# A change to a kernel

A Trainium2 kernel in raw Bass. Each change is traced through the code before it is run; then its result is given, and at the end why.

## The inputs

From the reference program:

~~~python
D_MODEL = 1024
BATCH = 1
SEQ = 512
DEPTH = 2
N_MIXERS = 2
N_CONV_LAYERS = (DEPTH + 1) // 2
N_SGU_LAYERS = DEPTH // 2
CONV_WIDTH = 3
SGU_WIDTH = 2 * D_MODEL
SGU_HEADS = 8
SGU_HEAD_DIM = SGU_WIDTH // SGU_HEADS
CHUNK = 128
N_EXPERTS = 16
N_GROUPS = 4
EXPERTS_PER_GROUP = N_EXPERTS // N_GROUPS
TOP_K = 2
EXPERT_FF = D_MODEL // 2
DEEPNORM_ALPHA = (2 * DEPTH) ** 0.25
DEEPNORM_BETA = (8 * DEPTH) ** -0.25
LN_EPS = 1e-5
kernel_name = 'hybrid_conv_sgu_grouped_moe_deepnorm'
_drawn_inputs = setup_inputs
def setup_inputs(seed: int = 0) -> dict:
    key = jax.random.key(seed)
    ks = jax.random.split(key, 20)
    f32 = jnp.float32
    D, E, F = D_MODEL, N_EXPERTS, EXPERT_FF
    nrm = lambda k, shape, scale: jax.random.normal(k, shape, f32) * scale
    return {
        'x': nrm(ks[0], (BATCH, SEQ, D), 1.0),
        'a_w_in': nrm(ks[1], (N_CONV_LAYERS, D, 3 * D), D ** -0.5),
        'a_conv_w': nrm(ks[2], (N_CONV_LAYERS, CONV_WIDTH, D), CONV_WIDTH ** -0.5),
        'a_w_out': nrm(ks[3], (N_CONV_LAYERS, D, D), D ** -0.5 * DEEPNORM_BETA),
        'b_w_in': nrm(ks[4], (N_SGU_LAYERS, D, 2 * SGU_WIDTH), D ** -0.5),
        'b_ln_g': 1.0 + nrm(ks[5], (N_SGU_LAYERS, SGU_WIDTH), 0.02),
        'b_ln_b': nrm(ks[6], (N_SGU_LAYERS, SGU_WIDTH), 0.02),
        'b_ws': nrm(ks[7], (N_SGU_LAYERS, SGU_HEADS, CHUNK, CHUNK), CHUNK ** -0.5),
        'b_bs': 1.0 + nrm(ks[8], (N_SGU_LAYERS, SGU_HEADS, CHUNK), 0.1),
        'b_w_out': nrm(ks[9], (N_SGU_LAYERS, SGU_WIDTH, D), SGU_WIDTH ** -0.5 * DEEPNORM_BETA),
        'router_w': nrm(ks[10], (D, E), D ** -0.5),
        'router_bias': nrm(ks[11], (E,), 0.01),
        'moe_w_gate': nrm(ks[12], (DEPTH, E, D, F), D ** -0.5),
        'moe_w_up': nrm(ks[13], (DEPTH, E, D, F), D ** -0.5),
        'moe_w_down': nrm(ks[14], (DEPTH, E, F, D), F ** -0.5 * DEEPNORM_BETA),
        'ln_mix_g': 1.0 + nrm(ks[15], (DEPTH, D), 0.02),
        'ln_mix_b': nrm(ks[16], (DEPTH, D), 0.02),
        'ln_ffn_g': 1.0 + nrm(ks[17], (DEPTH, D), 0.02),
        'ln_ffn_b': nrm(ks[18], (DEPTH, D), 0.02),
    }
def setup_inputs(seed=0):
    import zlib
    import numpy as np
    out = dict(_drawn_inputs(seed))
    spreads = {}
    factors = {'b_ln_g': 3.956, 'b_ln_b': 5.588}
    for name, (base, spread) in spreads.items():
        noise = np.random.default_rng([zlib.crc32(name.encode()), seed]).standard_normal(out[name].shape)
        drawn = base * np.exp(spread * noise) if base else spread * noise
        out[name] = __import__('jax').numpy.asarray(drawn.astype(out[name].dtype))
    for name, factor in factors.items():
        out[name] = (out[name] * factor).astype(out[name].dtype)
    return out
~~~

## The kernel

This version passes the check below. Parts that the changes do not touch are left out, as marked.

~~~python
import concourse.bass as bass
from concourse import mybir
from contextlib import ExitStack
F32 = mybir.dt.float32
F32R = mybir.dt.float32r
BF16 = mybir.dt.bfloat16
I32 = mybir.dt.int32
ALU = mybir.AluOpType
ACT = mybir.ActivationFunctionType
AX = mybir.AxisListType
P = 128
D = 1024
S = 512
NT = S // P
KD = D // P
BANK = 512
E = 16
# ... lines 18 to 20 left out
F = 512
KF = F // P
SGU = 2048
NC = SGU // P
H = 8
ALPHA = 4.0 ** 0.25
EPS = 1e-5
KB = 1024
UN = 1024
RING = 8
N_CONV = 3 * KD
CRING = 6
OUT0 = N_CONV
# ... lines 34 to 42 stand in the diff
    return MOE[layer] + (0 if e == 0 else GU + EU * (e - 1))
def dn0(layer, e):
    return MOE[layer] + (GU + EU * e + GU if e < E - 1 else GU + EU * e)
def slot_of(n):
    return n % CRING if n < N_CONV else (n + CRING - N_CONV % RING) % RING
MORE = 4
RAW_ORDER = [slot_of(MOE[0] + k) for k in range(RING)] + [RING + k for k in range(MORE)]
def layer_of(n):
    return next((l for l in (0, 1) if MOE[l] <= n < MOE[l] + E * EU), None)
def raw_slot(n):
    return slot_of(n) if layer_of(n) is None else RAW_ORDER[(n - MOE[layer_of(n)]) % len(RAW_ORDER)]
# ... lines 54 to 73 left out
class Chain:
    def __init__(self, eng, sem):
        self.eng, self.sem, self.n, self.i, self.per = eng, sem, 0, 0, 0
    def post(self, ins):
        ins.then_inc(self.sem, 1)
        self.n += 1
    def sync(self):
        self.eng.wait_ge(self.sem, self.n if isinstance(self.i, int) else self.i * self.per + self.n)
    def step(self, ins):
        self.post(ins)
        self.sync()
# ... lines 85 to 89 left out
def plus(c, i, k=2):
    return k * i + c if isinstance(i, int) else i * k + c
def is_zero(n):
    return isinstance(n, int) and n == 0
def hybrid_decoder(nc, x, x_t, w_dense0, w_moe, w_dense1, conv_w, router_w, router_bias,
                   w_s, b_s, v_gain, v_bias, ln_par, out):
    ctx = ExitStack()
    with ctx:
        base = -(-nc.sbuf_base // 64) * 64
        top = [base]
        def place(name, shape, dt, offset=None):
            size = 2 if dt == BF16 else 4
            for d in shape[1:]:
                size *= d
            if offset is None:
                offset = top[0]
                top[0] += -(-size // 32) * 32
                assert top[0] <= nc.sbuf_usable_end, (name, top[0], nc.sbuf_usable_end)
            else:
                offset += zone
            return nc.alloc_sbuf_tensor_at(name, shape, dt, offset=offset)
        raw = place("raw", [P, RING, UN], F32)
        hi = place("hi", [P, RING, UN], F32R)
        lo = place("lo", [P, RING, UN], F32R)
        zone = top[0]
        top[0] += 96 * KB
        X = place("X", [P, NT, D], F32, 80 * KB)
        xT_hi = place("xT_hi", [P, KD, S], F32R, 0)
        xT_lo = place("xT_lo", [P, KD, S], F32R, 16 * KB)
        xT_raw = place("xT_raw", [P, KD, S], F32, 32 * KB)
        bz_hi = place("bz_hi", [P, KD, S], F32R, 32 * KB)
        bz_lo = place("bz_lo", [P, KD, S], F32R, 48 * KB)
# ... lines 122 to 129 stand in the diff
        mix_par = [place(f"mix_par{l}", [P, 2, D], F32, o) for l, o in ((0, 72 * KB), (1, 48 * KB))]
        ffn_par = [place(f"ffn_par{l}", [P, 2, D], F32, o) for l, o in ((0, 72 * KB), (1, 40 * KB))]
        raw_more = [place(f"raw_more{l}", [P, MORE, UN], F32, o) for l, o in ((0, 40 * KB), (1, 64 * KB))]
        xg = place("xg", [P, 2, D], F32, 8 * KB)
        xgT_hi = place("xgT_hi", [P, KD, P], F32R, 16 * KB)
        xgT_lo = place("xgT_lo", [P, KD, P], F32R, 20 * KB)
        sgate = place("sgate", [P, F], F32, 24 * KB)
        hid = place("hid", [P, F], F32, 26 * KB)
        hT_hi = place("hT_hi", [P, KF, P], F32R, 28 * KB)
        hT_lo = place("hT_lo", [P, KF, P], F32R, 30 * KB)
        hT_last = [place(f"hT_last_{part}", [P, KF, P], F32R, o) for part, o in (("hi", 16 * KB), ("lo", 20 * KB))]
        y = place("y", [P, 2, D], F32, 32 * KB)
        w_over = [place(f"w_over{l}", [P, 2, 2 * UN], F32, o) for l, o in ((0, 40 * KB), (1, 48 * KB))]
# ... lines 143 to 162 left out
        ws_sum = place("ws_sum", [P, H, P], F32)
        bsb_at = top[0] - zone
        bsb = place("bsb", [P, H, P], F32)
        vg = place("vg", [P, NC], F32)
        vb = place("vb", [P, NC], F32)
# ... lines 168 to 178 left out
        v_offset = nc.alloc_sbuf_tensor_at("v_offset", [P, P], F32, offset=score_at)
        v_parts = nc.alloc_sbuf_tensor_at("v_parts", [P, NT, 4, 6], F32, offset=score_at)
# ... lines 181 to 218 left out
        ps = ctx.enter_context(nc.psum_tensor("ps", [P, 8, BANK], F32))
# ... lines 220 to 224 left out
        raw_in = [sem(f"raw_in{s}") for s in range((RING + MORE) // 2)]
        hi_ready = sem("hi_ready")
        lo_ready = sem("lo_ready")
        unit_used = sem("unit_used")
# ... lines 229 to 238 left out
        xt_lo = sem("xt_lo")
# ... lines 240 to 264 left out
        xmid_out = sem("xmid_out")
# ... lines 266 to 286 left out
        u_copied = sem("u_copied")
        v_ready = sem("v_ready")
        v_copied = sem("v_copied")
# ... lines 290 to 295 left out
        v_normed = sem("v_normed")
        v_normed_a = sem("v_normed_a")
        sg_ready = sem("sg_ready")
        sg_taken = sem("sg_taken")
        g_hi_ready = sem("g_hi_ready")
        g_lo_ready = sem("g_lo_ready")
# ... lines 302 to 304 left out
        def wait_lo(eng, n, step=0, i=0):
            eng.wait_ge(lo_ready, at(LO, n, step, i))
# ... lines 307 to 313 left out
        def split_hi(act, n, step=0, i=0):
            s = slot_of(n)
            if n % 2 == 0:
                act.wait_ge(raw_in[raw_slot(n) // 2], at(PAIRS, n, step, i) * 16)
            if BEFORE[n] is not None:
                act.wait_ge(unit_used, at(INDEX, BEFORE[n], step, i) + 1)
            nc.scalar.activation(hi[:, s, :], flat(raw_units(n)), ACT.Copy).then_inc(hi_ready, 1)
        def split_lo(eng, n, step=0, i=0):
            s = slot_of(n)
            eng.wait_ge(hi_ready, at(INDEX, n, step, i) + 1)
            eng.tensor_tensor(lo[:, s, :], flat(raw_units(n)), hi[:, s, :], ALU.subtract).then_inc(lo_ready, 1)
        def passes(out_, a_hi, a_lo, b_hi, b_lo, first, last):
            nc.tensor.matmul(out_, a_hi, b_hi, start=first, stop=False)
# ... lines 327 to 344 stand in the diff
        def rows_by_slot(chain, layer):
            by = scr[layer]["by_slot"]
            chain.step(nc.vector.scalar_tensor_tensor(out=by[:, :, 0], in0=by[:, :, 2], scalar=no_row[:, 1:2],
                                                      in1=by[:, :, 0], op0=ALU.mult, op1=ALU.add))
            return nc.vector.scalar_tensor_tensor(out=idx[:, :], in0=by[:, :, 0], scalar=no_row[:, 0:1],
                                                  in1=by[:, :, 1], op0=ALU.add, op1=ALU.add)
        def gates_of_slots(chain, layer):
            by = scr[layer]["by_slot"]
            chain.step(nc.vector.tensor_tensor(by[:, :, 4], by[:, :, 4], by[:, :, 5], ALU.add))
            return nc.vector.tensor_tensor(slot_gate[:, :], by[:, :, 4], by[:, :, 6], ALU.add)
        def out_rows(chain, layer):
            by = scr[layer]["by_slot"]
            chain.step(nc.vector.scalar_tensor_tensor(out=by[:, :, 0], in0=by[:, :, 3], scalar=float(S), in1=idx[:, :],
# ... lines 358 to 390 left out
        def overflow_pool(pool, layer, spare):
# ... lines 392 to 419 left out
            for turn in range(1, TILES):
                with pool.If(load > T * turn):
                    pool.wait_ge(xgT_ready, E * (layer + 1))
                    pool.wait_ge(o.idx, turn)
                    pool.wait_ge(lo_ready, LO[MOE[layer] + E * EU - 1])
# ... lines 425 to 429 left out
        def overflow_dve(dve, layer):
            o, load = over[layer], heavy(dve, layer)
            chain = Chain(dve, o.dve)
            for turn in range(1, TILES):
                q0 = E * (turn - 1)
                with dve.If(load > T * turn):
# ... lines 436 to 453 left out
                    with dve.Fori(0, E) as e:
                        dve.wait_ge(o.silu, e + (q0 + 1))
                        nc.vector.tensor_tensor(hid[0:T, :], sgate[0:T, :], ps[0:T, 1, :], ALU.mult).then_inc(o.hid, 1)
# ... lines 457 to 479 left out
        def overflow_pe(pe, layer, sum_by_slot):
            o, load = over[layer], heavy(pe, layer)
            def expert(turn, e):
# ... lines 483 to 489 left out
                for k in range(EP):
# ... lines 491 to 500 left out
                    for u in range(2):
                        r = 2 * k + u
                        for h in range(2):
                            cols = slice(u * UN + h * BANK, u * UN + (h + 1) * BANK)
# ... lines 505 to 522 left out
        def _(sp):
            def pair_of(w, c, i, k=2):
                j = plus(c, i, k)
                return w[j if isinstance(j, int) else sp.snap(j)]
            def load_pair(n, src, step=0, i=0):
                if raw_slot(n) >= RING and n - MOE[layer_of(n)] < len(RAW_ORDER):
                    sp.wait_ge(unit_used, MOE[layer_of(n)])
                if RAW_BEFORE[n] is not None:
                    wait_lo(sp, RAW_BEFORE[n] + 1, step, i)
                sp.dma_start(flat(raw_units(n, 2)), src).then_inc(raw_in[raw_slot(n) // 2], 16)
# ... lines 533 to 545 left out
            def experts(layer):
# ... lines 547 to 563 left out
                for k in range(DN // 2):
                    load_pair(dn0(layer, E - 1) + 2 * k, w_moe[layer, E - 1, GU // 2 + k, :, :])
            def sums(layer):
                sp.wait_ge(over_done, layer + 1)
                sp.wait_ge(lo_ready, LO[MOE[layer] + E * EU - 1])
                sp.wait_ge(y_out[0], 16 * 8 * (layer + 1))
                sp.wait_ge(y_out[1], 16 * (8 * layer + 7))
                for t in range(NT):
                    sp.dma_start(Y[layer][0][:, t, :], y_rows[layer][t * P:(t + 1) * P, :]).then_inc(first_in[t], 16)
                sp.wait_ge(y_out[1], 16 * 8 * (layer + 1))
                for t in range(NT):
                    sp.dma_start(Y[layer][1][:, t, :], y_rows[layer][S + t * P:S + (t + 1) * P, :]) \
# ... lines 576 to 586 stand in the diff
        def _(pool):
            chain = Chain(pool, pool_step)
            spare = pool.alloc_register("spare")
            for t_, v_ in ((eps, EPS), (ones_b, 1.0), (ones_f, 1.0), (warm, 1.0)):
                chain.post(nc.gpsimd.memset(t_[:, :], v_))
            chain.step(nc.gpsimd.memset(ch[:, 0:2], 0.0))
            chain.post(nc.gpsimd.affine_select(out=ident[:, :], in_=ones_f[:, :], compare_op=ALU.is_equal, fill=0.0,
                                               base=0, pattern=[[-1, P]], channel_multiplier=1))
            chain.post(nc.gpsimd.affine_select(out=tri[:, :], in_=ones_b[:, :], compare_op=ALU.is_ge, fill=0.0,
                                               base=0, pattern=[[1, P]], channel_multiplier=-1))
            chain.post(nc.gpsimd.affine_select(out=earlier[:, :, :],
# ... lines 598 to 616 left out
            def fetch(layer, c, i=0):
                e, b, n = plus(c, i), c % 2, plus(c + E * layer, i)
                if c + E * layer >= 2:
                    pool.wait_ge(xgT_ready, n - 1)
                    pool.wait_ge(xg_in[b], plus(16 * ((c + E * layer) // 2), i, 16))
# ... lines 622 to 651 left out
            pool.dma_start(bsb[:, :, :].rearrange("p h i -> p (h i)"), b_s.partition_broadcast(P)).then_inc(bs_in, 16)
            experts(1)
            overflow_pool(pool, 1, spare)
            for t in range(NT - 1):
                pool.wait_ge(scaled, t + 1)
                pool.wait_ge(par_in, 32 * 4)
                nc.gpsimd.tensor_tensor(X[:, t, :], X[:, t, :], ffn_par[1][:, 1, :], ALU.add).then_inc(normed_p, 1)
        @block.scalar
        def _(act):
# ... lines 661 to 663 left out
            def preload(func):
                preloads.step(nc.scalar.activation(warm[:, :], eps[:, :], func))
# ... lines 666 to 668 left out
            for c in range(4):
                act.wait_ge(xt_in[c], 16)
                copy(xT_hi[:, 2 * c:2 * c + 2, :], xT_raw[:, 2 * c:2 * c + 2, :]).then_inc(xt_hi, 1)
# ... lines 672 to 675 left out
            act.dma_start(ws_sum[:, :, :], w_s).then_inc(ws_in, 16)
# ... lines 677 to 679 left out
            def conv_tile(c, i, ahead):
# ... lines 681 to 683 left out
                act.wait_ge(unit_used, plus(3 * c + 3, i, 6))
# ... lines 685 to 689 left out
                copy(tile_of(bz_hi, j), z[:, :]).then_inc(bz_hi_ready, 1)
# ... lines 691 to 704 left out
            def root(q, t):
                act.wait_ge(var_ready, q + 1)
                nc.scalar.activation(std[:, t:t + 1], mv[:, t, 1:2], ACT.Sqrt, bias=eps[:, :]).then_inc(std_ready, 1)
# ... lines 708 to 753 left out
            def experts(layer):
                m0 = E * layer
                def x_hi(c, i=0):
                    act.wait_ge(xgT_ready, plus(c + m0 + 1, i))
                    copy(xgT_hi[:, :, 0:T], slots(ps[:, 5:7, :])).then_inc(xgT_hi_ready, 1)
                def silu(c, step=0, i=0):
                    act.wait_ge(unit_used, at(INDEX, gu0(layer, c) + GU - 1, step, i) + 1)
                    if c + m0:
                        act.wait_ge(hid_ready, plus(c + m0, i))
                    nc.scalar.activation(sgate[0:T, :], ps[0:T, 0, :], ACT.Silu).then_inc(silu_ready, 1)
                def h_hi(c, i=0, dst=hT_hi):
                    act.wait_ge(hT_ready, plus(c + m0 + 1, i))
                    copy(dst[:, :, 0:T], slots(ps[:, 4:5, :])).then_inc(hT_hi_ready, 1)
                def y_copy(c, step=0, i=0, bank=2):
                    act.wait_ge(unit_used, at(INDEX, dn0(layer, c) + DN - 1, step, i) + 1)
                    e = plus(c, i)
                    if c + m0 >= 2:
                        act.wait_ge(y_out[c % 2], plus(16 * ((c + m0) // 2), i, 16))
# ... lines 772 to 776 left out
                def turn(e, i=0):
# ... lines 778 to 783 left out
                    for k in range(GU - 1, EU):
                        split_hi(act, n0 + k, step, i)
                    y_copy(e, step, i)
                    h_hi(e + 1, i)
                def last_turns():
                    n0 = dn0(layer, E - 2)
                    for k in range(2 * DN - 1):
                        split_hi(act, n0 + k)
                    silu(E - 1)
                    split_hi(act, n0 + 2 * DN - 1)
                    h_hi(E - 1, dst=hT_last[0])
# ... lines 795 to 801 stand in the diff
                residual(layer, 3)
                params(layer, 1, ffn_par[layer])
                for k in range(GU - 1):
                    split_hi(act, gu0(layer, 1) + k)
                silu(0)
                x_hi(1)
                split_hi(act, gu0(layer, 1) + GU - 1)
                h_hi(0)
                turn(0)
                turn(1)
                with act.Fori(0, 6) as i:
                    turn(2, i)
                    turn(3, i)
# ... lines 815 to 821 stand in the diff
                else:
                    act.wait_ge(normed, 4 + t + 1 if layer == 0 else 8 + 4 + 1)
                if layer == 1:
                    act.dma_start(out[t * P:(t + 1) * P, :], X[:, t, :]).then_inc(out_done, 16)
                    return
                act.dma_start(x_mid[t * P:(t + 1) * P, :], X[:, t, :]).then_inc(xmid_out, 16)
                for h in range(2):
                    act.wait_ge(tr_ready, TR_FFN + 2 * t + h + 1)
                    copy(xT_hi[:, 4 * h:4 * h + 4, t * P:(t + 1) * P],
                         ps[:, TRF[t] + h, :].rearrange("p (k s) -> p k s", k=4)).then_inc(xt_hi, 1)
            def combine(layer):
                preload(ACT.Sqrt)
                nc.scalar.activation(warm[:, :], eps[:, :], ACT.Copy).then_inc(over_done, 1)
                root(8 * layer + 4, 0)
                def scale(t):
# ... lines 837 to 849 stand in the diff
                        scale(t - 1)
                    for t in range(NT):
                        finish(1, t)
            params(0, 0, mix_par[0])
            norm_and_route(0)
            experts(0)
# ... lines 856 to 879 stand in the diff
            act.wait_ge(v_stats, 2)
            for js in V_PARTS:
# ... lines 882 to 894 stand in the diff
            norm_and_route(1)
            experts(1)
            overflow_act(act, 1)
            combine(1)
            act.wait_ge(out_done, 16 * NT)
        @block.vector
        def _(dve):
            chain = Chain(dve, dve_step)
            def own_lo(n, step=0, i=0):
                split_lo(dve, n, step, i)
            for c in range(4):
                dve.wait_ge(xt_hi, c + 1)
                nc.vector.tensor_tensor(xT_lo[:, 2 * c:2 * c + 2, :], xT_raw[:, 2 * c:2 * c + 2, :],
                                        xT_hi[:, 2 * c:2 * c + 2, :], ALU.subtract).then_inc(xt_lo, 1)
# ... lines 909 to 914 left out
            dve.wait_ge(xt_lo, 4)
            def conv_tile(c, i, ahead):
# ... lines 917 to 929 left out
                nc.vector.tensor_tensor(z[:, :], z[:, :], ps[:, bank, :], ALU.mult).then_inc(bz_ready, 1)
# ... lines 931 to 949 left out
            def norm(q, t, par, n_par, last_step=True):
# ... lines 951 to 959 left out
                nc.vector.scalar_tensor_tensor(out=X[:, t, :], in0=X[:, t, :], scalar=rstd[:, t:t + 1],
                                               in1=par[:, 1, :], op0=ALU.mult, op1=ALU.add).then_inc(normed, 1)
            def mix_norm(layer, t):
                if t < NT - 1:
                    dve.wait_ge(mix_ready, (NT - 1) * layer + t + 1)
                else:
                    dve.wait_ge(unit_used, gu0(layer, 0))
                if layer == 0:
                    dve.wait_ge(x_in, 16)
                    b = (6, 0)[t % 2]
                    cols, src = slice(0, D), ps[:, b:b + 2, :].rearrange("p b n -> p (b n)")
                else:
                    cols, src = slice(BANK, D), ps[:, 4 + t, :]
                nc.vector.scalar_tensor_tensor(out=X[:, t, cols], in0=X[:, t, cols], scalar=ALPHA, in1=src,
                                               op0=ALU.mult, op1=ALU.add).then_inc(mix_taken, 1)
# ... lines 975 to 1051 left out
            def experts(layer):
                m0 = E * layer
                def x_lo(c, i=0):
                    dve.wait_ge(xgT_hi_ready, plus(c + m0 + 1, i))
                    nc.vector.tensor_tensor(xgT_lo[:, :, 0:T], slots(ps[:, 5:7, :]), xgT_hi[:, :, 0:T], ALU.subtract) \
                             .then_inc(xgT_lo_ready, 1)
                def hidden(c, i=0):
                    dve.wait_ge(silu_ready, plus(c + m0 + 1, i))
                    if c + m0:
                        dve.wait_ge(hT_ready, plus(c + m0, i))
                    nc.vector.tensor_tensor(hid[0:T, :], sgate[0:T, :], ps[0:T, 1, :], ALU.mult).then_inc(hid_ready, 1)
                def h_lo(c, i=0, parts=(hT_hi, hT_lo)):
                    dve.wait_ge(hT_hi_ready, plus(c + m0 + 1, i))
                    nc.vector.tensor_tensor(parts[1][:, :, 0:T], slots(ps[:, 4:5, :]), parts[0][:, :, 0:T], ALU.subtract) \
                             .then_inc(hT_lo_ready, 1)
                def turn(e, i=0, gates=False):
# ... lines 1068 to 1074 left out
                    x_lo(e + 2, i)
                    for k in range(GU - 1, EU):
                        own_lo(n0 + k, step, i)
                    h_lo(e + 1, i)
                def last_turns():
                    n0 = dn0(layer, E - 2)
                    for k in range(2 * DN - 1):
                        own_lo(n0 + k)
                    hidden(E - 1)
                    own_lo(n0 + 2 * DN - 1)
# ... lines 1085 to 1091 stand in the diff
                    own_lo(gu0(layer, 1) + k)
                hidden(0)
                x_lo(1)
                own_lo(gu0(layer, 1) + GU - 1)
                h_lo(0)
                turn(0, gates=True)
                turn(1)
                with dve.Fori(0, 6) as i:
                    turn(2, i)
                    turn(3, i)
# ... lines 1102 to 1108 stand in the diff
                        dve.wait_ge(xt_hi, 4 + 2 * t + h + 1)
                        dst = slice(4 * h, 4 * h + 4), slice(t * P, (t + 1) * P)
                        nc.vector.tensor_tensor(xT_lo[:, dst[0], dst[1]],
                                                ps[:, TRF[t] + h, :].rearrange("p (k s) -> p k s", k=4),
                                                xT_hi[:, dst[0], dst[1]], ALU.subtract).then_inc(xt_lo, 1)
                for t in range(NT):
                    dve.wait_ge(first_in[t], 16 * (layer + 1))
                    chain.post(nc.vector.tensor_tensor(X[:, t, :], X[:, t, :], Y[layer][0][:, t, :], ALU.add))
                def first(t):
                    dve.wait_ge(second_in[t], 16 * (layer + 1))
                    chain.sync()
                    chain.step(nc.vector.tensor_tensor(X[:, t, :], X[:, t, :], Y[layer][1][:, t, :], ALU.add))
                    moments(8 * layer + 4 + t, t)
                def second(t):
                    norm(8 * layer + 4 + t, t, ffn_par[layer], 2 + 2 * layer, last_step=layer == 0 or t == NT - 1)
                first(0)
                if layer == 1:
                    first(1)
                    for t in range(NT):
                        second(t)
# ... lines 1129 to 1159 stand in the diff
                if t < NT - 1:
                    chain.post(ins)
            ins.then_inc(v_stats, 1)
            dve.wait_ge(v_root, 1)
            chain.step(nc.vector.reciprocal(rstd[:, :], std[:, :]))
            nc.vector.scalar_tensor_tensor(out=nmr[:, :], in0=mv[:, :, 0], scalar=-1.0, in1=rstd[:, :],
                                           op0=ALU.mult, op1=ALU.mult).then_inc(v_stats, 1)
            for js in V_PARTS:
                for t in (0, 1):
                    nc.vector.tensor_scalar(V[:, js, t, :], V[:, js, t, :], mv[:, t, 0:1], rstd[:, t:t + 1],
# ... lines 1170 to 1182 stand in the diff
                                               in1=v_offset[:, None, :].to_broadcast([P, NT, P]),
                                               op0=ALU.mult, op1=ALU.add).then_inc(sg_taken, 1)
# ... lines 1185 to 1196 stand in the diff
            for t in range(NT):
                nc.vector.scalar_tensor_tensor(out=X[:, t, 0:BANK], in0=X[:, t, 0:BANK], scalar=ALPHA, in1=ps[:, t, :],
                                               op0=ALU.mult, op1=ALU.add).then_inc(nh0_taken, 1)
            dve.wait_ge(nh0_taken, NT)
            norm_and_route(1)
# ... lines 1202 to 1205 left out
        def _(pe):
            def conv_tile(c, i=0):
                j = plus(c, i)
                if c >= 2:
                    pe.wait_ge(bz_ready, j - 1)
                for g in range(3):
# ... lines 1212 to 1214 left out
                    for k in range(KD):
                        if c == 0 and g == 0 and k % 2 == 0:
                            pe.wait_ge(xt_lo, k // 2 + 1)
# ... lines 1218 to 1220 left out
                    ins.then_inc(unit_used, 1)
# ... lines 1222 to 1237 left out
            def mix(layer, t, between):
# ... lines 1239 to 1242 left out
                tok = slice(t * P, (t + 1) * P)
                for m, (k, h, n) in enumerate(steps):
                    s = slot_of(n)
                    if layer == 0:
# ... lines 1247 to 1249 left out
                        if t == 1 and m == 0:
                            pe.wait_ge(bz_ready, KD)
# ... lines 1252 to 1254 left out
                        cols, bank = slice(h * BANK, (h + 1) * BANK), (6, 0)[t % 2] + h
                        last_of_unit = h == 1
                        first, last = k == 0, k == KD - 1
                    else:
# ... lines 1259 to 1261 left out
                        cols, bank = slice((k % 2) * BANK, (k % 2 + 1) * BANK), 4 + t
                        last_of_unit = k % 2 == 1
                        first, last = k == 0, k == NC - 1
                    ins = passes(ps[:, bank, :], a_hi, a_lo, hi[:, s, cols], lo[:, s, cols], first, last)
                    if t == NT - 1 and last_of_unit:
                        ins.then_inc(unit_used, 1)
# ... lines 1268 to 1326 left out
            def experts(layer):
                m0 = E * layer
                def turn_x(c, i=0):
                    pe.wait_ge(xg_in[c % 2], plus(16 * ((c + m0) // 2 + 1), i, 16))
                    if c + m0:
                        pe.wait_ge(xgT_lo_ready, plus(c + m0, i))
# ... lines 1333 to 1336 left out
                def gate_up(c, step=0, i=0):
                    pe.wait_ge(xgT_lo_ready, plus(c + m0 + 1, i))
                    if c + m0:
                        pe.wait_ge(hid_ready, plus(c + m0, i))
                    for k in range(GU):
# ... lines 1342 to 1344 left out
                        for h in range(2):
                            cols = slice(h * F, (h + 1) * F)
                            ins = passes(ps[0:T, h, :], xgT_hi[:, k, 0:T], xgT_lo[:, k, 0:T], hi[:, s, cols], lo[:, s, cols],
                                         k == 0, k == GU - 1)
                        ins.then_inc(unit_used, 1)
                def turn_h(c, i=0):
                    pe.wait_ge(hid_ready, plus(c + m0 + 1, i))
                    if c + m0:
                        pe.wait_ge(hT_lo_ready, plus(c + m0, i))
# ... lines 1354 to 1357 left out
                def down(c, step=0, i=0, units=range(DN), bank=2, parts=(hT_hi, hT_lo)):
                    pe.wait_ge(hT_lo_ready, plus(c + m0 + 1, i))
                    if c + m0 and bank == 2:
                        pe.wait_ge(y_copied, plus(c + m0, i))
                    for k in units:
# ... lines 1363 to 1365 left out
                        for h in range(2):
                            cols = slice(h * BANK, (h + 1) * BANK)
                            ins = passes(ps[0:T, bank + h, :], parts[0][:, k, 0:T], parts[1][:, k, 0:T], hi[:, s, cols], lo[:, s, cols],
                                         k == 0, k == DN - 1)
                        ins.then_inc(unit_used, 1)
# ... lines 1371 to 1384 left out
                with pe.Fori(0, 6) as i:
# ... lines 1386 to 1392 left out
                down(E - 1, bank=5, parts=hT_last)
            mix_and_route(0)
            experts(0)
            overflow_pe(pe, 0, sum_by_slot)
            def turned(t):
# ... lines 1398 to 1454 stand in the diff
                for kk in range(2):
                    k = 2 * m + kk
                    pe.wait_ge(g_lo_ready, k + 1)
                    for t in range(NT):
                        tok, cols = slice(t * P, (t + 1) * P), slice(kk * BANK, (kk + 1) * BANK)
                        a_hi, a_lo = (part[:, tok] for part in gated(k))
# ... lines 1461 to 1468 stand in the diff
            overflow_pe(pe, 1, sum_by_slot)
def _pairs(units):
    n = units.shape[0] // 2
    return units.reshape(n, 2, P, UN).transpose(0, 2, 1, 3).reshape(n, P, 2 * UN)
def kernel(**inputs):
    import numpy as np
    from concourse import bacc
    from concourse.bass_utils import run_bass_kernel_spmd
    a = {k: np.asarray(v) for k, v in inputs.items()}
    x = a["x"][0]
    cols = lambda w: w.reshape(KD, P, -1, P).transpose(2, 1, 0, 3).reshape(-1, P, UN)
    conv_in = cols(a["a_w_in"][0]).reshape(3, KD, P, UN).transpose(1, 0, 2, 3).reshape(N_CONV, P, UN)
    w_dense0 = _pairs(np.concatenate([conv_in, a["a_w_out"][0].reshape(KD, P, UN)]))
# ... lines 1482 to 1488 stand in the diff
    w_moe = np.concatenate([gate_up, down], axis=2).transpose(0, 1, 2, 4, 3, 5).reshape(2, E, EU // 2, P, 2 * UN)
    data = {
        "x": x,
        "x_t": x.T.reshape(4, 2, P, S).transpose(0, 2, 1, 3).reshape(4, P, 2 * S),
        "w_dense0": w_dense0,
        "w_moe": w_moe,
        "w_dense1": w_dense1,
        "conv_w": a["a_conv_w"][0].reshape(3, KD, P).transpose(2, 1, 0),
        "router_w": a["router_w"].reshape(KD, P, E).transpose(1, 0, 2),
# ... lines 1498 to 1514 left out
~~~

## The check

Each version is built for the chip and then run in the instruction-level simulator with its race detector on. The run must end, and the outputs must be finite and agree with the reference within bounds. A version can fail by a data race, a semaphore race, a deadlock, NaN or inf, wrong values, a read of memory that it has not written, or a refusal by the build. The simulator fills memory that was never written with NaN and refuses most reads of bytes that still belong to an earlier tile.

## Change 1, to the kernel above

~~~diff
--- before.py
+++ after.py
@@ -34,9 +34,9 @@
 GU, DN = KD, KF
 EU = GU + DN
 MOE = [OUT0 + KD, 0]
-U0 = MOE[0] + E * EU
-V0 = U0 + NC
-SO0 = V0 + 16
+V0 = MOE[0] + E * EU
+U0 = V0 + 16
+SO0 = U0 + NC
 MOE[1] = SO0 + 16
 UNITS = MOE[1] + E * EU
 def gu0(layer, e):
@@ -122,8 +122,8 @@
         cgate = place("cgate", [P, S], F32, 64 * KB)
         ch = place("ch", [P, 2 + S], F32, 66 * KB)
         z = place("z", [P, S], F32, 69 * KB)
-        U = place("U", [P, NC, S], F32, 32 * KB)
-        V = place("V", [P, NC, NT, P], F32, 64 * KB)
+        V = place("V", [P, NC, NT, P], F32, 32 * KB)
+        U = place("U", [P, NC, S], F32, 64 * KB)
         g2_hi = place("g2_hi", [P, NC // 2, S], F32R, 32 * KB)
         g2_lo = place("g2_lo", [P, NC // 2, S], F32R, 64 * KB)
         xTt = [place(f"xTt{l}", [P, KD, P], F32, o) for l, o in ((0, 8 * KB), (1, 56 * KB))]
@@ -327,18 +327,19 @@
             nc.tensor.matmul(out_, a_hi, b_lo, start=False, stop=False)
             return nc.tensor.matmul(out_, a_lo, b_hi, start=False, stop=last)
         TRB = (2, 0)
-        TRF = (2, 4, 2, 2)
+        TRF = (2, 4, 2, 4)
         LGB = (4, 2)
         IDB = (5, 3)
         V_PARTS = (slice(0, 4), slice(4, NC))
-        UB = (0, 1, 4, 5, 6, 7, 2, 3)
+        VB = ((0, 6, 0, 6), (2, 4, 2, 4))
+        LAG = 3
         TR_MIX, TR_FFN = (0, 4 * NT), 2 * NT
         def tile_of(t, j):
             return t[:, j, :] if isinstance(j, int) else t[:, bass.ds(j, 1), :].rearrange("p a s -> p (a s)")
         def gated(j):
             if j < NC // 2:
-                return xT_hi[:, j, :], xT_lo[:, j, :]
-            return g2_hi[:, j - NC // 2, :], g2_lo[:, j - NC // 2, :]
+                return g2_hi[:, j, :], g2_lo[:, j, :]
+            return xT_hi[:, j - NC // 2, :], xT_lo[:, j - NC // 2, :]
         def slots_hot(eng, out_, pos, t):
             return eng.tensor_tensor(out_[:, :, :], iota_s[:, None, :].to_broadcast([P, E, P]),
                                      pos[:, t, :, None].to_broadcast([P, E, P]), ALU.is_equal)
@@ -576,11 +577,11 @@
                       .then_inc(second_in[t], 16)
             experts(0)
             for k in range(4):
-                load_pair(U0 + 2 * k, w_dense1[k, :, :])
+                load_pair(V0 + 2 * k, w_dense1[k, :, :])
             sums(0)
             with sp.Fori(0, 5) as i:
                 for m in range(4):
-                    load_pair(U0 + 8 + 2 * m, pair_of(w_dense1, 4 + m, i, 4), RING, i)
+                    load_pair(V0 + 8 + 2 * m, pair_of(w_dense1, 4 + m, i, 4), RING, i)
             experts(1)
             sums(1)
         @block.gpsimd
@@ -795,7 +796,7 @@
                     y_copy(E - 2)
                     if layer == 0:
                         for k in range(4):
-                            split_hi(act, U0 + k)
+                            split_hi(act, V0 + k)
                     y_copy(E - 1, bank=5)
                 preload(ACT.Silu)
                 x_hi(0)
@@ -815,7 +816,7 @@
                 last_turns()
                 if layer == 0:
                     for k in range(4):
-                        split_hi(act, U0 + 4 + k)
+                        split_hi(act, V0 + 4 + k)
             def finish(layer, t):
                 if layer == 1 and t < NT - 1:
                     act.wait_ge(normed_p, t + 1)
@@ -837,13 +838,10 @@
                     act.wait_ge(rooted, t + 1)
                     nc.scalar.activation(X[:, t, :], X[:, t, :], ACT.Copy, scale=rstd[:, t:t + 1]).then_inc(scaled, 1)
                 if layer == 0:
-                    root(5, 1)
-                    finish(0, 0)
-                    finish(0, 1)
-                    root(6, 2)
-                    root(7, 3)
-                    finish(0, 2)
-                    finish(0, 3)
+                    for t in range(1, NT):
+                        root(4 + t, t)
+                        finish(0, t - 1)
+                    finish(0, NT - 1)
                 else:
                     for t in range(1, NT):
                         root(8 + 4 + t, t)
@@ -856,24 +854,22 @@
             overflow_act(act, 0)
             combine(0)
             preload(ACT.Gelu)
-            with act.Fori(0, 2) as i:
-                for a in range(8):
-                    act.wait_ge(unit_used, plus(U0 + a + 1, i, 8))
-                    nc.scalar.activation(tile_of(U, plus(a, i, 8)), ps[:, UB[a], :], ACT.Gelu).then_inc(u_copied, 1)
-                    split_hi(act, U0 + 8 + a, RING, i)
-            act.wait_ge(xmid_out, 16 * NT)
-            for nb in range(4):
+            def v_copy(half, t, b):
+                nb = 2 * half + b
+                if t < NT - 1:
+                    act.wait_ge(v_ready, 2 * (NT - 1) * half + 2 * t + b + 1)
+                else:
+                    act.wait_ge(unit_used, V0 + 8 * half + 4 * b + 4)
+                nc.scalar.activation(V[:, 4 * nb:4 * nb + 4, t, :],
+                                     ps[:, VB[half][t] + b, :].rearrange("p (j c) -> p j c", j=4),
+                                     ACT.Gelu).then_inc(v_copied, 1)
+            for half in range(2):
                 for t in range(NT):
-                    if t < NT - 1:
-                        act.wait_ge(v_ready, (NT - 1) * nb + t + 1)
-                    else:
-                        act.wait_ge(unit_used, V0 + 4 * nb + 4)
-                    nc.scalar.activation(V[:, 4 * nb:4 * nb + 4, t, :],
-                                         ps[:, (nb % 2) * 4 + t, :].rearrange("p (j c) -> p j c", j=4),
-                                         ACT.Gelu).then_inc(v_copied, 1)
-                if nb < 3:
-                    for k in range(4):
-                        split_hi(act, V0 + 8 + 4 * nb + k)
+                    for b in range(2):
+                        if t == NT - 1:
+                            for k in range(4):
+                                split_hi(act, V0 + 8 + 8 * half + 4 * b + k)
+                        v_copy(half, t, b)
             preload(ACT.Sqrt)
             act.wait_ge(v_stats, 1)
             nc.scalar.activation(std[:, :], mv[:, :, 1], ACT.Sqrt, bias=eps[:, :]).then_inc(v_root, 1)
@@ -882,13 +878,23 @@
                 for t in (2, 3):
                     nc.scalar.activation(V[:, js, t, :], V[:, js, t, :], ACT.Identity, scale=rstd[:, t:t + 1],
                                          bias=nmr[:, t:t + 1]).then_inc(v_normed_a, 1)
-            for j in range(NC):
+            def g_hi(j):
                 act.wait_ge(g_ready, j + 1)
                 copy(gated(j)[0], U[:, j, :]).then_inc(g_hi_ready, 1)
+            preload(ACT.Gelu)
+            act.wait_ge(xmid_out, 16 * NT)
+            for a in range(NC):
+                act.wait_ge(unit_used, U0 + a + 1)
+                nc.scalar.activation(U[:, a, :], ps[:, a % 4, :], ACT.Gelu).then_inc(u_copied, 1)
+                split_hi(act, U0 + 8 + a)
+                if LAG <= a < LAG + NC // 2:
+                    g_hi(a - LAG)
+            for j in range(NC // 2, NC):
+                g_hi(j)
                 if j % 2:
-                    split_hi(act, SO0 + 4 + (j - 1) // 2)
+                    split_hi(act, SO0 + 8 + (j - NC // 2) // 2)
+            act.wait_ge(g_lo_ready, NC)
             act.dma_start(X[:, :, :], x_mid.ap().rearrange("(t p) d -> p t d", p=P)).then_inc(x_back, 16)
-            act.wait_ge(g_lo_ready, NC)
             params(1, 0, mix_par[1])
             for n in range(12, 16):
                 split_hi(act, SO0 + n)
@@ -1085,7 +1091,7 @@
                     h_lo(E - 1, parts=hT_last)
                     if layer == 0:
                         for k in range(4):
-                            own_lo(U0 + k)
+                            own_lo(V0 + k)
                 x_lo(0)
                 route_gates(layer)
                 for k in range(GU - 1):
@@ -1102,7 +1108,7 @@
                 last_turns()
                 if layer == 0:
                     for k in range(4):
-                        own_lo(U0 + 4 + k)
+                        own_lo(V0 + 4 + k)
             def combine(layer):
                 def x_lo(t):
                     for h in range(2):
@@ -1129,31 +1135,27 @@
                         if t + 2 < NT:
                             first(t + 2)
                 else:
-                    second(0)
-                    first(1)
-                    second(1)
-                    x_lo(0)
-                    first(2)
-                    x_lo(1)
-                    second(2)
-                    first(3)
-                    second(3)
-                    x_lo(2)
-                    x_lo(3)
+                    for t in range(1, NT):
+                        second(t - 1)
+                        first(t)
+                        x_lo(t - 1)
+                    second(NT - 1)
+                    x_lo(NT - 1)
             norm_and_route(0)
             experts(0)
             overflow_dve(dve, 0)
             combine(0)
-            with dve.Fori(0, 2) as i:
-                for a in range(8):
-                    own_lo(U0 + 8 + a, RING, i)
-            for nb in range(4):
+            def v_part(half, t, b):
+                nb = 2 * half + b
+                dve.wait_ge(v_copied, 2 * NT * half + 2 * t + b + 1)
+                chain.post(nc.vector.bn_stats(v_parts[:, t, nb, :], V[:, 4 * nb:4 * nb + 4, t, :]))
+            for half in range(2):
                 for t in range(NT):
-                    dve.wait_ge(v_copied, NT * nb + t + 1)
-                    chain.post(nc.vector.bn_stats(v_parts[:, t, nb, :], V[:, 4 * nb:4 * nb + 4, t, :]))
-                for k in range(4):
-                    if nb < 3:
-                        own_lo(V0 + 8 + 4 * nb + k)
+                    for b in range(2):
+                        if t == NT - 1:
+                            for k in range(4):
+                                own_lo(V0 + 8 + 8 * half + 4 * b + k)
+                        v_part(half, t, b)
             chain.sync()
             for t in range(NT):
                 ins = nc.vector.bn_aggr(mv[:, t, :], v_parts[:, t, :, :].rearrange("p a b -> p (a b)"))
@@ -1170,13 +1172,11 @@
                                             ALU.subtract, ALU.mult).then_inc(v_normed, 1)
             dve.wait_ge(bs_in, 16)
             dve.wait_ge(ws_copied, 2)
-            def g_lo(j):
-                dve.wait_ge(g_hi_ready, j + 1)
-                nc.vector.tensor_tensor(gated(j)[1], U[:, j, :], gated(j)[0], ALU.subtract).then_inc(g_lo_ready, 1)
-            for j in range(NC):
-                h = j // 2
-                chain.step(nc.vector.scalar_tensor_tensor(out=v_offset[:, :], in0=ws_sum[:, h, :], scalar=vb[:, j:j + 1],
-                                                          in1=bsb[:, h, :], op0=ALU.mult, op1=ALU.add))
+            def offset(j):
+                chain.step(nc.vector.scalar_tensor_tensor(out=v_offset[:, :], in0=ws_sum[:, j // 2, :], scalar=vb[:, j:j + 1],
+                                                          in1=bsb[:, j // 2, :], op0=ALU.mult, op1=ALU.add))
+            def gate(j):
+                offset(j)
                 dve.wait_ge(sg_ready, j + 1)
                 nc.vector.scalar_tensor_tensor(out=V[:, j, :, :], in0=ps[:, 4 + j % 4, :].rearrange("p (t i) -> p t i", t=NT),
                                                scalar=vg[:, j:j + 1],
@@ -1185,12 +1185,22 @@
                 dve.wait_ge(sg_taken, j + 1)
                 nc.vector.tensor_tensor(U[:, j, :], U[:, j, :], V[:, j, :, :].rearrange("p t i -> p (t i)"), ALU.mult) \
                          .then_inc(g_ready, 1)
-                if j:
-                    g_lo(j - 1)
-                if j >= 2 and j % 2 == 0:
-                    own_lo(SO0 + 4 + (j - 2) // 2)
-            g_lo(NC - 1)
-            for n in range(11, 16):
+            def g_lo(j):
+                dve.wait_ge(g_hi_ready, j + 1)
+                nc.vector.tensor_tensor(gated(j)[1], U[:, j, :], gated(j)[0], ALU.subtract).then_inc(g_lo_ready, 1)
+            for a in range(NC):
+                if a >= LAG:
+                    gate(a - LAG)
+                own_lo(U0 + 8 + a)
+                if LAG < a <= LAG + NC // 2:
+                    g_lo(a - LAG - 1)
+            for j in range(NC // 2, NC):
+                g_lo(j)
+                if j + LAG + 2 < NC:
+                    gate(j + LAG + 2)
+                if j % 2:
+                    own_lo(SO0 + 8 + (j - NC // 2) // 2)
+            for n in range(12, 16):
                 own_lo(SO0 + n)
             dve.wait_ge(x_back, 16)
             dve.wait_ge(unit_used, SO0 + 8)
@@ -1398,57 +1408,64 @@
                 if t > 1:
                     pe.wait_ge(xt_lo, 4 + 2 * t)
                 turn_tile(4 + t, t, TRF[t])
-            def u_tile(a, tok):
+            def v_tile(half, t, between=None):
+                if half == 0:
+                    if t >= 2:
+                        pe.wait_ge(v_copied, 2 * (t - 1))
+                    pe.wait_ge(xt_lo, 4 + 2 * (t + 1))
+                elif t >= 2:
+                    pe.wait_ge(v_copied, 2 * NT + 2 * (t - 1))
+                tok = slice(t * P, (t + 1) * P)
+                for b in range(2):
+                    for m in range(4):
+                        n = V0 + 8 * half + 4 * b + m
+                        s = slot_of(n)
+                        if t == 0:
+                            wait_lo(pe, n)
+                        for kk in range(2):
+                            k, cols = 2 * m + kk, slice(kk * BANK, (kk + 1) * BANK)
+                            ins = passes(ps[:, VB[half][t] + b, :], xT_hi[:, k, tok], xT_lo[:, k, tok],
+                                         hi[:, s, cols], lo[:, s, cols], k == 0, k == KD - 1)
+                        if t == NT - 1:
+                            ins.then_inc(unit_used, 1)
+                        elif m == 3:
+                            ins.then_inc(v_ready, 1)
+                    if b == 0 and between is not None:
+                        between()
+            def u_tile(a):
                 n, s = U0 + a, slot_of(U0 + a)
+                if a >= 4:
+                    pe.wait_ge(u_copied, a - 3)
                 wait_lo(pe, n)
                 for k in range(KD):
                     w = slice(k * P, (k + 1) * P)
-                    ins = passes(ps[:, UB[a % 8], tok], hi[:, s, w], lo[:, s, w], xT_hi[:, k, tok], xT_lo[:, k, tok],
+                    ins = passes(ps[:, a % 4, :], hi[:, s, w], lo[:, s, w], xT_hi[:, k, :], xT_lo[:, k, :],
                                  k == 0, k == KD - 1)
-                return ins
-            turned(0)
-            turned(1)
-            pe.wait_ge(xt_lo, 4 + 4)
-            for a in range(6):
-                u_tile(a, slice(0, S // 2))
-                if a in (1, 3):
-                    turned((a + 3) // 2)
-            pe.wait_ge(xt_lo, 4 + 2 * NT)
-            for a in range(NC):
-                if a >= 8:
-                    pe.wait_ge(u_copied, a - 7)
-                u_tile(a, slice(S // 2, S) if a < 6 else slice(0, S)).then_inc(unit_used, 1)
-            for nb in range(4):
-                for m in range(4):
-                    n, s = V0 + 4 * nb + m, slot_of(V0 + 4 * nb + m)
-                    wait_lo(pe, n)
-                    for kk in range(2):
-                        k = 2 * m + kk
-                        for t in range(NT):
-                            if k == 0:
-                                if nb < 2:
-                                    pe.wait_ge(u_copied, 9 + UB.index(4 * nb + t))
-                                else:
-                                    pe.wait_ge(v_copied, NT * (nb - 2) + t + 1)
-                            tok, cols = slice(t * P, (t + 1) * P), slice(kk * BANK, (kk + 1) * BANK)
-                            ins = passes(ps[:, (nb % 2) * 4 + t, :], xT_hi[:, k, tok], xT_lo[:, k, tok],
-                                         hi[:, s, cols], lo[:, s, cols], k == 0, k == KD - 1)
-                            if k == KD - 1 and t < NT - 1:
-                                ins.then_inc(v_ready, 1)
-                    ins.then_inc(unit_used, 1)
+                ins.then_inc(unit_used, 1)
             def spatial(j):
                 if j >= 4:
                     pe.wait_ge(sg_taken, j - 3)
+                if j == 0:
+                    pe.wait_ge(v_normed, 2)
+                    pe.wait_ge(v_normed_a, 2)
+                if j == 4:
+                    pe.wait_ge(v_normed, 4)
+                    pe.wait_ge(v_normed_a, 4)
                 for t in range(NT):
                     ins = nc.tensor.matmul(ps[:, 4 + j % 4, t * P:(t + 1) * P], V[:, j, t, :], wcT[:, j // 2, :],
                                            start=True, stop=True)
                 ins.then_inc(sg_ready, 1)
-            pe.wait_ge(v_normed, 2)
-            pe.wait_ge(v_normed_a, 2)
-            for j in range(4):
-                spatial(j)
-            pe.wait_ge(v_normed, 4)
-            pe.wait_ge(v_normed_a, 4)
+            turned(0)
+            for t in range(NT):
+                v_tile(0, t, between=(lambda t=t: turned(t + 1)) if t < NT - 1 else None)
+            for t in range(NT):
+                v_tile(1, t)
+            pe.wait_ge(v_copied, 4 * NT)
+            for a in range(NC):
+                u_tile(a)
+                if a >= LAG:
+                    spatial(a - LAG)
+            pe.wait_ge(u_copied, NC)
             for m in range(8):
                 n, s = SO0 + m, slot_of(SO0 + m)
                 wait_lo(pe, n)
@@ -1461,8 +1478,8 @@
                         ins = passes(ps[:, t, :], a_hi, a_lo, hi[:, s, cols], lo[:, s, cols], k == 0, k == NC - 1)
                     if kk == 1:
                         ins.then_inc(unit_used, 1)
-                    if k + 4 < NC:
-                        spatial(k + 4)
+                    if k + NC - LAG < NC:
+                        spatial(k + NC - LAG)
             pe.wait_ge(sg_taken, NC)
             mix_and_route(1)
             experts(1)
@@ -1482,7 +1499,7 @@
     b_in = a["b_w_in"][0]
     blocks = lambda w: (w.reshape(w.shape[0] // (2 * P), 2, P, w.shape[1] // BANK, BANK)
                         .transpose(3, 0, 2, 1, 4).reshape(-1, P, UN))
-    w_dense1 = _pairs(np.concatenate([cols(b_in[:, :SGU]), blocks(b_in[:, SGU:]), blocks(a["b_w_out"][0])]))
+    w_dense1 = _pairs(np.concatenate([blocks(b_in[:, SGU:]), cols(b_in[:, :SGU]), blocks(a["b_w_out"][0])]))
     gate_up = np.stack([a["moe_w_gate"], a["moe_w_up"]], axis=3)
     gate_up = gate_up.reshape(2, E, GU // 2, 2, P, UN)
     down = a["moe_w_down"].reshape(2, E, DN // 2, 2, P, UN)
~~~

### Trace

1. Hunks in order.
- Unit order becomes V0, U0, SO0. MOE[0]=32, so V0=224, U0=240, SO0=256.
- V moves to 32–64 KB and U to 64–96 KB (U now covers X at 80–96 KB). g2_hi (32–48 KB) and g2_lo (64–80 KB) stay.
- TRF[3]=4; VB and LAG=3 are new; `gated(j)` gives g2 for j<8 and xT for j≥8.
- SP loads and early split_hi/own_lo are renamed from U0 to V0.
- ACT combine(0): roots and finishes interleaved. V phase: `v_copy`. U phase: Gelu from bank a%4, `g_hi`, x_back DMA after `g_lo_ready` NC.
- DVE combine(0) reordered; `v_part`; new `gate`/`g_lo` loops.
- PE: `v_tile`, `u_tile`, `spatial` interleaved; wait on `u_copied` NC; spatial(13..15) inside the SO loop.
- Host: w_dense1 order follows the units.

2. Banks in half 0. turned(t) uses TRF[t], TRF[t]+1: 2/3, 4/5, 2/3, 4/5. v_tile(0,t) uses 0/1, 6/7, 0/1, 6/7. The two sets are disjoint. Reuse at t=2 waits `v_copied` 2, which covers (0,0,b); t=3 waits 4, which covers (0,1,b). turned(2) waits `xt_lo` 8 and turned(3) waits 10, met by x_lo(1) and x_lo(2)'s predecessors; v_tile(0,t) has already waited `4 + 2 * (t + 1)` before `between()`, so the bank's earlier readers are done. Closed.

3. Banks in half 1: 2/3, 4/5, 2/3, 4/5. The last readers of turned(2) and turned(3) are covered by `xt_lo` 12, waited in v_tile(0,3). t=2 waits `v_copied` 10, t=3 waits 12: copies (1,0,b) and (1,1,b). `v_ready` counts two per t<3, so 6·half+2t+b+1 matches. No gap here.

4. Unit flow in the V phase. At t=3, ACT runs split_hi(V0+8+k) before v_copy(0,3,0). With an 8-slot ring its predecessor is V0+k, released in v_tile(0,3). That tile needs `v_copied` 4, issued earlier by ACT. BEFORE is defined in lines left out. DVE own_lo follows in the same order and PE's `wait_lo` at (1,0) is met. In half 1 the splits cover V0+16..23 = U0..U0+7. In the U loop they cover U0+8..U0+23 = SO0+7. Then SO0+8..11 at j=9,11,13,15, and 12..15. Every unit is split once on both engines.

5. V at 32–64 KB against Y, ffn_par and xg/y users: the placement of Y is in lines left out. U's X half: `act.wait_ge(xmid_out, 16 * NT)` stands before the first Gelu into U. The x_back DMA into X now waits `g_lo_ready` NC, after the last read of U[8..15]. Both closed.

6. Are all gates issued? First DVE loop: `gate(a - LAG)` for a=3..15 gives j=0..12, and g_lo(a−4) for a=4..11 gives 0..7. Second loop: `gate(j + LAG + 2)` at j=8,9,10 gives 13,14,15. PE issues spatial 0..12, then 13,14,15 at k=0,1,2. spatial(15) waits `sg_taken` 12, already met. ACT g_hi(0..7) at a=3..10, then 8..15. g_hi(13) needs gate(13), which needs spatial(13) after SO k=0; that needs `u_copied` 16, lo of SO0 and `g_lo_ready` 1. All are available. split_hi(SO0+8) at j=9 needs SO0 released at k=1, needing `g_lo_ready` 2. No cycle appears.

7. Aliasing of g2_hi with V. V[:, j] is 2 KB at 32+2j KB; g2_hi[:, j] is the same 2 KB. `g_hi(j)` waits `g_ready` j+1, the multiply that last reads V[j]. spatial(j), PE's read of V[j], precedes gate(j) through `sg_ready`. Closed for j=0..7.

8. Aliasing of g2_lo with U. g2_lo[:, j] at 64+2j KB is U[:, j]. g_lo(j) computes `U[j] − g2_hi[j]` in place, after `g_hi_ready` j+1, which follows ACT's read of U[j]. Same access pattern, and the value is right.

9. xT overwrite. g_hi(8) writes xT_hi[:,0], read by u_tile(15). ACT waited `unit_used` U0+16 at a=15 before it. g_lo(8) waits `g_hi_ready` 9. Closed for both parts.

10. Is U[:, j] written before gate(j) reads it? The writer is ACT: `activation(U[:, a, :], ps[:, a % 4, :], ACT.Gelu).then_inc(u_copied, 1)`. The reader is DVE: `tensor_tensor(U[:, j, :], U[:, j, :], V...)`. DVE has no printed wait on `u_copied`; the chain must be indirect.
- gate(j) waits `sg_ready` j+1, incremented by spatial(j), issued after u_tile(j+3).
- u_tile(a) waits `u_copied` a−3 only `if a >= 4`. At a=j+3 this is `u_copied` ≥ j, which covers U[0..j−1], one short. At j=0 there is no wait at all. The PE path does not close it.
- The other path: gate(j) runs at trip a=j+3. DVE has previously run own_lo(U0+8+a') for a' ≤ j+2, each waiting `hi_ready` of that unit. ACT issues split_hi(U0+8+a') directly after the Gelu of U[a'].
- For j=0: own_lo(U0+10) waits on split_hi(U0+10), issued after Gelu U[0], U[1], U[2]. The Trainium skill's PSUM page states that ScalarE's queue is strict FIFO.
- A semaphore path exists: split_hi(U0+8+a') waits `unit_used` for unit U0+a', that is u_tile(a'), which waited `u_copied` a'−3. With a'=j+2 this is j−1, weaker still.
- g_hi waits concern `g_ready`, not `u_copied`. So no semaphore chain reaches Gelu U[j]'s own increment before gate(j) for j≤12. The link rests on a later ACT instruction's `hi_ready` increment implying that the Gelu two trips earlier has completed.
- For j=13..15, spatial follows `pe.wait_ge(u_copied, NC)`, closed.

11. Comparable link in PE: u_tile(0) writes bank 0 after `v_copied` 16, closed. spatial banks 4–7 are covered by the same wait, and reuse by `sg_taken` j−3. SO matmuls into banks 0–3 follow `u_copied` NC.

12. combine(0) on ACT and DVE. ACT: root(4), root(5), finish(0), root(6), finish(1), root(7), finish(2), finish(3). DVE: first(0), second(0), first(1), x_lo(0), second(1), first(2), x_lo(1), and so on. root(5) needs first(1), which needs only second(0) before it. finish(0) needs turned(0). finish(1) needs turned(1), issued after v_tile(0,0) b=0, needing `xt_lo` 6 from x_lo(0) and units V0..V0+3 split earlier. second(1) needs root(5). x_lo(2) needs finish(2), after root(7), which needs first(3), issued before x_lo(2). The chain advances to the end.

13. v_normed waits. `v_normed` 2 and `v_normed_a` 2 at j=0, 4 and 4 at j=4 match V_PARTS. ACT normalises before the U loop, while PE's u_tile(0..3) need no ACT work beyond splits already issued. v_offset and v_parts share bytes as before, with bn_aggr ahead of `v_root`.

14. Weighing. No deadlock, count mismatch or wrong value was found. The riskiest access is DVE's read of U[:, j] in gate(j). It is ordered by `eng.wait_ge(hi_ready, ...)` in own_lo(U0+8+j+2), whose increment comes from an ACT instruction issued after the Gelu on a FIFO queue, on completion of an instruction two trips later. If that link does not count as ordering, the failure is a data race at gate(0). The single in-order ACT pipeline makes the link likely to hold, so the forecast is a pass, with a data race as the alternative.

Verdict before the run: it passes the check (chance of passing: 57 in 100).

### Result

The version deadlocked.

~~~text
DeadlockException: Deadlock detected!
simulate(): machine quiescent with 21 timeline(s) still parked — deadlock:
  core 0 I-11215: parked on SemWait { wait: SyncWait { sync_type: semaphore, id: 107, ant_name: Some("lo_ready"), wait_mode: sem_ge_reg, wait_value: None, wait_reg: Some("SP_tmp_413") }, receive_overhead_ns: 0 }
  core 0 I-1411: parked on SemWait { wait: SyncWait { sync_type: semaphore, id: 147, ant_name: Some("xrow_out0"), wait_mode: sem_ge_imm, wait_value: Some(32), wait_reg: None }, receive_overhead_ns: 8 }
  core 0 I-2979: parked on SemWait { wait: SyncWait { sync_type: semaphore, id: 136, ant_name: Some("tr_ready"), wait_mode: sem_ge_imm, wait_value: Some(15), wait_reg: None }, receive_overhead_ns: 8 }
  core 0 I-4861: parked on SemWait { wait: SyncWait { sync_type: semaphore, id: 121, ant_name: Some("xt_hi"), wait_mode: sem_ge_imm, wait_value: Some(11), wait_reg: None }, receive_overhead_ns: 7 }
[cut]
~~~

## Trying a fix

The printed lines show a wait for `tr_ready` 15 and one for `xt_hi` 11; the owners' names and the remaining timelines are cut. With `TR_FFN` = 8, 15 is t=3, h=0 in ACT's `finish(0, 3)`; 11 is `x_lo(3)` on DVE. Both need `turned(3)`. PE issues it from `between()` inside `v_tile(0, 2)`, behind `pe.wait_ge(v_copied, 2 * (t - 1))`, a wait for 2. ACT makes those copies only after `combine(0)`, whose last call is `finish(0, 3)`. That closes a cycle, set off by the loop `v_tile(0, t, between=...)`; trace step 12 stopped before it. A repair can issue `turned(3)` before the first `v_copied` wait. Dropping that wait would leave banks 0/1 unguarded, so the call moves. `turned(1)` and `turned(2)` stand behind no such wait.

~~~diff
--- before.py
+++ after.py
@@ -1458,5 +1458,7 @@
             turned(0)
             for t in range(NT):
-                v_tile(0, t, between=(lambda t=t: turned(t + 1)) if t < NT - 1 else None)
+                if t == 2:
+                    turned(3)
+                v_tile(0, t, between=(lambda t=t: turned(t + 1)) if t < 2 else None)
             for t in range(NT):
                 v_tile(1, t)
~~~

`turned(3)` now waits only for `xt_lo` 10 and, likely, the fourth norm; `finish(0, 2)`, `x_lo(2)` and `second(3)` need nothing later from PE. ACT then reaches `v_copy`, and `v_copied` 2 arrives. Banks 4/5 were drained at `xt_lo` 8. The order of transposes and all counts stay. The hidden risk is step 10's read of `U[:, j]`; the passing kernel already trusts a later instruction's increment, in `v_stats` after `bn_aggr`, so a pass is likelier than not. Chance of passing: 72 in 100.

The patched version passed the check.

The pass confirms the cycle through `turned(3)`: the patched version gets past it, still under the same bank guards. The patch cures the fault. The `b == 0` matmuls of `v_tile(0, 2)` now stand behind the fourth tile's transposes. The norm named in the forecast was a guess at left-out lines. The patched version was not run on a chip.

## Why change 1 failed

The rule comes from the code: a `wait_ge` holds everything after it in its engine's stream, so whatever its producer needs from that engine must stand ahead of it. In the kernel before the change the same `finish` wait was safe, because `turned(2)` and `turned(3)` stood before PE's first wait on `u_copied`.

A chip would hang too (not run): the Trainium skill, "Debugging Trainium Hangs", names unsatisfiable semaphore waits as a cause of hangs.

The trace in hindsight. Step 12 went wrong. It followed the chain only to "x_lo(2) needs finish(2)" and closed with "The chain advances to the end." It listed `finish(3)` in the ACT order but never checked what that call needs from PE.

Step 2 had the blocking wait in hand: "Reuse at t=2 waits `v_copied` 2, which covers (0,0,b)". It checked what the wait covers and assumed that ACT could reach those copies. The printed ACT order shows that it cannot.

Step 2 also misattributes `xt_lo` 10, which `x_lo(2)` itself meets. Step 14's "No deadlock" is false.

The second suspicion, DVE's read of `U[:, j]` in step 10 with no printed wait on `u_copied`, stands unchanged in the patched version. The race detector accepted it there, which settles nothing about the chip.

To carry over. When a raw Bass change adds a wait to an engine's stream, or moves work behind one, find where the increment stands in the producing engine's stream, and check that every wait ahead of it can be met first. Follow the chain through the last tile, not only the first ones.
